# A change to a kernel

A Trainium2 kernel in Tile. Each change is traced through the code before it is run; then its result is given, and at the end why.

## The inputs

From the reference program:

~~~python
D_MODEL = 1024
BATCH = 1
SEQ = 1024
DEPTH = 1
N_MIXERS = 2
N_HGRN_LAYERS = (DEPTH + N_MIXERS - 1) // N_MIXERS
N_ATTN_LAYERS = (DEPTH - 1 + N_MIXERS - 1) // N_MIXERS
HGRN_HEAD_DIM = 128
HGRN_HEADS = D_MODEL // HGRN_HEAD_DIM
HGRN_CHUNK = 64
ATTN_HEADS = 16
ATTN_HEAD_DIM = D_MODEL // ATTN_HEADS
DILATED_GROUPS = ((128, 1), (512, 4), (2048, 16))
N_GROUPS = len(DILATED_GROUPS)
ATTN_BLOCK = 128
MLP_HIDDEN = 4 * D_MODEL
NORM_EPS = 1e-6
MIX_WIDTH = D_MODEL
CONV_WIDTH = MIX_WIDTH // 2
CONV_GROUPS = 8
CONV_K = 3
RET_WIDTH = MIX_WIDTH - CONV_WIDTH
RET_HEADS = 4
RET_HEAD_DIM = RET_WIDTH // RET_HEADS
RET_CHUNK = 128
ROPE_BASE = 10000.0
D_FF = 4 * D_MODEL
IN_COLS = 3 * CONV_WIDTH + 4 * RET_WIDTH
_drawn_inputs = setup_inputs
def setup_inputs(seed=0):
    out = dict(first_inputs(seed))
    for name, value in second_inputs(seed + 1).items():
        if name != "x":
            out[name + "_2"] = value
    return out
def setup_inputs(seed=0):
    import zlib
    import numpy as np
    out = dict(_drawn_inputs(seed))
    spreads = {}
    factors = {'hgrn_out_norm': 3.254, 'ret_norm_g_2': 3.215, 'norm_mlp': 2.721, 'conv_norm_g_2': 2.883}
    for name, (base, spread) in spreads.items():
        noise = np.random.default_rng([zlib.crc32(name.encode()), seed]).standard_normal(out[name].shape)
        drawn = base * np.exp(spread * noise) if base else spread * noise
        out[name] = __import__('jax').numpy.asarray(drawn.astype(out[name].dtype))
    for name, factor in factors.items():
        out[name] = (out[name] * factor).astype(out[name].dtype)
    return out
~~~

## The kernel

This version passes the check below. Parts that the changes do not touch are left out, as marked.

~~~python
from collections import defaultdict, deque
from contextlib import ExitStack
import numpy as np
import concourse.bacc as bacc
import concourse.bass as bass
import concourse.tile as tile
from concourse import mybir
from concourse.bass_utils import run_bass_kernel_spmd
F32 = mybir.dt.float32
F32R = mybir.dt.float32r
I32 = mybir.dt.int32
U8 = mybir.dt.uint8
AF = mybir.ActivationFunctionType
ALU = mybir.AluOpType
MUL, ADD, SUB, MAX = ALU.mult, ALU.add, ALU.subtract, ALU.max
AX = mybir.AxisListType
P = 128
T = 1024
D = 1024
KT = 8
HALF = 512
NCH = 8
EPS = 1e-6
HEAD_SCALE = float(np.float32(128.0) ** np.float32(-0.5))
N_SLOTS = 50
N_TMP = 8
N_LOOK = 2
N_SLABS = 204
FIRST_MLP, SECOND_MLP = 40, 140
MLP_SLABS = 64
SCAN_AT = (0, 0, 2, 5, 7, 8, 10, 12, 15, 16, 21, 24)
RETENTION_AT = (2, 4, 5, 5, 13, 14)
CONV_NORM_AT = (2, 4, 5)
CONV_SPLIT_AT = (50, 52, 54, 56)
GATE_AT = (0, 1)
INPUT_AT = (0, 0, 1, 4, 1, 3)
# ... lines 37 to 39 left out
LOAD_W_AT = (4, 3)
EIGHTH0_AT = (5, 12, 7, 15, 10, 17, 12, 15, 11, 17, 14, 18, 14, 18)
EIGHTH_AT = (15, 21, 13, 18, 20, 22, 21, 24, 22, 25, 25, 27, 26, 28)
HIDDEN_AT = (1, 0, 2)
RESIDUAL_AT = (5, 3)
TAIL_AT = (35, 37, 45, 43, 47, 49, 55, 55, 40, 48)
COMBINE_AT = (13, 18, 23, 23)
INPUT_BY = "GGVV"
# ... lines 48 to 51 left out
HIDDEN_BY = "GVVV"
EIGHTHS = (3, 0, 1, 2, 4, 5, 6)
STORED_SPLIT = ("one",)
B4 = (1, 4)
M_16, M_DIAG, M_N = 768, 896, 1152
C_IDENT, C_ONES = 0, 128
C_NMIX, C_NMLP, C_NFIN, C_LB, C_ONORM, C_N1, C_N2, C_FIN = (256 + 8 * i for i in range(8))
C_CW, C_CG, C_RG, C_ZETA, C_BLK = 320, 332, 336, 340, 344
C_N = 346
class Slots:
    def __init__(self, pool, n):
        self.pool = pool
        self.ready = deque(range(n))
        self.where = {}
        self.count = 0
    def get(self, name, dt=F32, shape=(P, T)):
        if not self.ready:
            raise RuntimeError(f"no slot is left for {name}")
        i = self.ready.popleft()
        self.count += 1
        t = self.pool.tile(list(shape), dt, tag=f"s{i}", name=f"{name}_{self.count}")
        self.where[id(t)] = (i, t, name)
        return t
    def put(self, *tiles):
        for t in tiles:
            self.ready.append(self.where.pop(id(t))[0])
class Kernel:
    def __init__(self, tc, ctx, x, w, consts, masks, tab, out):
        self.tc, self.nc = tc, tc.nc
        self.low = self.nc.vector
        self.x_dram, self.w_dram, self.c_dram = x, w, consts
        self.m_dram, self.tab_dram, self.out_dram = masks, tab, out
        cp = ctx.enter_context(tc.tile_pool(name="consts", bufs=1))
        self.cp = cp
        self.sm = ctx.enter_context(tc.tile_pool(name="small", bufs=2))
        self.tp = ctx.enter_context(tc.tile_pool(name="tmp", bufs=N_TMP))
        self.slots = Slots(ctx.enter_context(tc.tile_pool(name="slots", bufs=1)), N_SLOTS)
        self.acc = ctx.enter_context(tc.tile_pool(name="acc", bufs=4, space=bass.MemoryType.PSUM))
        self.ps2 = ctx.enter_context(tc.tile_pool(name="ps2", bufs=4, space=bass.MemoryType.PSUM))
        self.slot = 0
        self.plan = defaultdict(list)
        self.n = 0
        self.stage = {}
        self.split = {}
        self.next_load = 0
        self.next_split = 0
        self.next_use = 0
        self.look = N_LOOK
        self.apart = 0
        self.limit = FIRST_MLP
        self.dram = ctx.enter_context(tc.tile_pool(name="dram", bufs=1, space=bass.MemoryType.DRAM))
    def by(self, letters):
        return [{"G": self.nc.gpsimd, "V": self.nc.vector}[c] for c in letters]
    def nm(self, s):
        self.n += 1
        return f"{s}{self.n}"
    def tmp(self, shape=(P, HALF), dt=F32):
        return self.tp.tile(list(shape), dt, tag="tmp", name=self.nm("tmp"))
    def bank(self, shape=(P, HALF)):
        return self.ps2.tile(list(shape), F32, tag="ps2", name=self.nm("ps"))
    def accb(self):
        return self.acc.tile([P, HALF], F32, tag="acc", name=self.nm("acc"))
    def col(self, i, n=1):
        return self.cs[:, i:i + n]
    def at(self, delay, fn):
        self.plan[self.slot + delay].append(fn)
    def tick(self):
        while self.slot in self.plan:
            for fn in self.plan.pop(self.slot):
                fn()
        self.slot += 1
    def drain(self):
        while self.plan:
            self.tick()
    def load_next(self):
        i = self.next_load
        self.next_load += 1
        t = self.slots.get("w")
        self.nc.sync.dma_start(t, self.w_dram[i])
        self.stage[i] = t
    def load_to(self, n):
        while self.next_load < n:
            self.load_next()
    def split_next(self, apart=0):
        i = self.next_split
        self.next_split += 1
        st = self.stage.pop(i)
        hi, lo = self.split[i] = (self.slots.get("hi", F32R), self.slots.get("lo", F32R))
        self.nc.scalar.copy(hi, st)
        def low():
            self.low.tensor_tensor(lo, st, hi.bitcast(F32), op=SUB)
            self.slots.put(st)
        if apart:
            self.at(apart, low)
        else:
            low()
    def split_of(self, src):
        hi = self.slots.get("hi", F32R)
        lo = self.slots.get("lo", F32R)
        self.nc.scalar.copy(hi, src)
        self.low.tensor_tensor(lo, src, hi.bitcast(F32), op=SUB)
        return hi, lo
    def use(self, n=1):
        i = self.next_use
        self.next_use += n
        while self.next_split < min(i + n, self.limit):
            self.split_next()
        for _ in range(self.next_split, min(i + max(n, self.look + 1), self.limit)):
            self.at(1, lambda: self.split_next(self.apart))
        while self.next_load < min(i + max(n, self.look + 1) + 2, self.limit + 2):
            self.load_next()
        return [self.split.pop(j) for j in range(i, i + n)]
    def done(self, ws):
        for hi, lo in ws:
            self.slots.put(hi, lo)
    def mm3(self, ps, ah, al, bh, bl, start, stop):
        mm = self.nc.tensor.matmul
        mm(ps, lhsT=ah, rhs=bh, start=start, stop=False)
        mm(ps, lhsT=ah, rhs=bl, start=False, stop=False)
        mm(ps, lhsT=al, rhs=bh, start=False, stop=stop)
    def unit(self, w, src, half):
        hi, lo = w
        ps = self.accb()
        tk = slice(half * HALF, (half + 1) * HALF)
        for k in range(KT):
            xh, xl = src[k]
            c = slice(k * P, (k + 1) * P)
            self.mm3(ps, hi[:, c], lo[:, c], xh[:, tk], xl[:, tk], k == 0, k == KT - 1)
            if k == 3:
                self.tick()
        self.tick()
        return ps
    def unit_b(self, ws, src, pair, ps=None):
        if ps is None:
            ps = self.accb()
        for j in range(2):
            self.col_b(ws, src, 2 * pair + j, range(KT), ps[:, j * 256:(j + 1) * 256])
            self.tick()
        return ps
    def col_b(self, ws, src, t, ks, ps, ends=(0, KT - 1)):
        for k in ks:
            hi, lo = ws[k // 4]
            xh, xl = src[k]
            c = slice((k % 4) * 256, (k % 4 + 1) * 256)
            tk = slice(t * P, (t + 1) * P)
            self.mm3(ps, xh[:, tk], xl[:, tk], hi[:, c], lo[:, c], k == ends[0], k == ends[1])
    def rsqrt(self, ss, n, scale, square=False, engine=None):
        ve = engine or self.nc.vector
        ms = self.sm.tile([P, n], F32, tag=f"ms{n}", name=self.nm("ms"))
        z = self.sm.tile([P, n], F32, tag=f"z{n}", name=self.nm("z"), bufs=4)
        t = self.sm.tile([P, n], F32, tag=f"t{n}", name=self.nm("t"))
        dv = self.nc.vector
        dv.tensor_scalar(ms, ss, scale, EPS, op0=MUL, op1=ADD)
        dv.tensor_scalar(z.bitcast(I32), ms.bitcast(I32), -0.5, 1597463007.0, op0=MUL, op1=ADD)
        for _ in range(3):
            ve.tensor_tensor(t, z, z, op=MUL)
            if engine is None:
                ve.scalar_tensor_tensor(t, t, -0.5, ms, op0=MUL, op1=MUL)
                ve.scalar_tensor_tensor(z, t, 1.5, z, op0=ADD, op1=MUL)
            else:
                ve.tensor_tensor(t, t, ms, op=MUL)
                ve.tensor_scalar(t, t, -0.5, 1.5, op0=MUL, op1=ADD)
                ve.tensor_tensor(z, t, z, op=MUL)
        if square:
            ve.tensor_tensor(z, z, z, op=MUL)
        return z
    def square_in(self, xt, j, half, sqs, gain=1.0, engine=None, late=False):
        tk = slice(half * HALF, (half + 1) * HALF)
        if j == 0:
            self.nc.scalar.activation(sqs[:, tk], xt[:, tk], AF.Square, scale=gain)
            return lambda: None
        s = self.tmp()
        self.nc.scalar.activation(s, xt[:, tk], AF.Square, scale=gain)
        def add():
            (engine or self.nc.vector).tensor_tensor(sqs[:, tk], sqs[:, tk], s, op=ADD)
        return add if late else add()
    def split_x(self, xt, gain, u, half, late=False):
        tk = slice(half * HALF, (half + 1) * HALF)
        uh, ul = u
        self.nc.scalar.activation(uh[:, tk], xt[:, tk], AF.Copy, scale=gain)
        def low():
            self.nc.vector.scalar_tensor_tensor(ul[:, tk], xt[:, tk], gain, uh[:, tk].bitcast(F32), op0=MUL, op1=SUB)
        return low if late else low()
    def stats(self, sqs, chunks, ps=None):
        if ps is None:
            ps = self.bank()
        for c in chunks:
            t = slice(c * P, (c + 1) * P)
            self.nc.tensor.matmul(ps[:, c:c + 1], lhsT=sqs[:, t], rhs=self.col(C_ONES), start=True, stop=True)
        return ps
    def spread(self, z, n):
        b = self.tmp()
        bv = b.rearrange("p (c k) -> p c k", k=P)[:, :n]
        self.nc.vector.tensor_tensor(bv, self.ident[:, None, :].to_broadcast([P, n, P]),
                                     z[:, :, None].to_broadcast([P, n, P]), op=MUL)
        return b
    def turn(self, b, n=4):
        ps = self.bank()
        self.nc.tensor.matmul(ps[:, :n * P], lhsT=self.cs[:, C_ONES:C_ONES + P], rhs=b[:, :n * P], start=True, stop=True)
        return ps
    def norm_rows(self, sqs, half, rb, square=False, delay=2, then=None):
        ps = self.stats(sqs, range(4 * half, 4 * half + 4))
        z = self.rsqrt(ps[:, 4 * half:4 * half + 4], 4, 1.0 / D, square)
        b = self.spread(z, 4)
        def fin():
            pr = self.turn(b)
            self.nc.scalar.copy(rb[:, half * HALF:(half + 1) * HALF], pr)
            if then is not None:
                then()
        self.at(delay, fin)
        return z
    def hgrn_scan(self, h, qf, kr, f, v):
        nc, S = self.nc, self.slots
        mm, ve, po = nc.tensor.matmul, nc.vector, nc.gpsimd
        a = self.a_bufs[h % 2]
        a3 = a.rearrange("p (c t) -> p c t", t=P)
        ac = self.ac[:, h % 2 * 256:(h % 2 + 1) * 256]
        st = {"off": 0}
        def small(ps, rhs, n):
            for t in range(0, T, 32):
                r = t % P
                mm(ps[r:r + 32, t // P * n:(t // P + 1) * n], lhsT=kr[:, t:t + 32], rhs=rhs(t), start=True, stop=True)
            return ps[:, :NCH * n]
        def diag():
            ps = small(self.bank(), lambda t: qf[:, t:t + 32], 32)
            ve.copy_predicated(ac, self.masks[:, M_DIAG:M_N], ps)
            st["tots"] = S.get("tots")
# ... lines 279 to 305 left out
        def scores(i):
# ... lines 307 to 309 left out
            for t in range(0, T, 32):
                rv = st[i, t // HALF][:, :768].rearrange("p (v x) -> p v x", v=6)
                r, c, x = t % P, t // P * 8, t % HALF // 4
                mm(pv[r:r + 32, :, c:c + 8], lhsT=kr[:, t:t + 32], rhs=rv[:, :, x:x + 8], start=True, stop=True)
            def keep():
                mask = self.masks[:, i * 384:(i + 1) * 384].rearrange("p (v m b) -> p v m b", v=6, b=b)
                pm = ps.rearrange("p (v m b) -> p v m b", v=6, b=b)
                av = ac.rearrange("p (m j b) -> p j m b", j=4, b=b)
                for j, v0, v1 in ((1, 0, 3), (2, 3, 5), (3, 5, 6)):
                    ve.copy_predicated(av[:, j:], mask[:, v0:v1], pm[:, v0:v1])
            return keep
        def totals(i, tot):
            b = B4[i]
            n = T // (4 * b)
            tv = tot.rearrange("p (n j) -> p n j", j=4)
            e = self.tmp()
            ev = e[:, :2 * n].rearrange("p (n j) -> p n j", j=2)
            new = st["tots"][:, st["off"]:st["off"] + n]
            st["off"] += n
            ve.tensor_tensor(ev[:, :, 1], tv[:, :, 2], tv[:, :, 3], op=MUL)
            ve.tensor_tensor(ev[:, :, 0], tv[:, :, 1], ev[:, :, 1], op=MUL)
            ve.tensor_tensor(new, tv[:, :, 0], ev[:, :, 0], op=MUL)
            return new, ev
        def keys(i, tot, ev):
            b = B4[i]
            n = T // (4 * b)
            tv = tot.rearrange("p (n j) -> p n j", j=4)
            kv = kr.rearrange("p (n j b) -> p n j b", j=4, b=b)
            ve.tensor_tensor(kv[:, :, 0:2], kv[:, :, 0:2], ev[:, :, :, None].to_broadcast([P, n, 2, b]), op=MUL)
            ve.tensor_tensor(kv[:, :, 2], kv[:, :, 2], tv[:, :, 3:4].to_broadcast([P, n, b]), op=MUL)
        def level0():
            for half in range(2):
                queries(0, half, f)
            st["d1"], st["e0"] = totals(0, f)
        def level1():
            keep = scores(0)
            for half in range(2):
                advance(0, half, f)
                queries(1, half, st["d1"])
            keys(0, f, st["e0"])
            keep()
            st["tot"], st["e1"] = totals(1, st["d1"])
            S.put(f)
        def level2():
            keep = scores(1)
            for half in range(2):
                advance(1, half, st["d1"])
            keys(1, st["d1"], st["e1"])
            keep()
        def level(b):
# ... lines 360 to 368 left out
            else:
                av = a.rearrange("p (n two b) -> p n two b", two=2, b=b)
                nb = P // (2 * b)
                for c in range(NCH):
                    for j in range(nb):
                        r = slice(2 * b * j, 2 * b * j + b)
                        mm(ps[r, c * b:(c + 1) * b], lhsT=kv[:, c * nb + j, 0, :], rhs=qv[:, c * nb + j, 1, :],
                           start=True, stop=True)
                for j in range(nb):
                    r = slice(2 * b * j, 2 * b * j + b)
# ... lines 379 to 389 left out
        def krt():
            st["krt"] = t = S.get("krt")
            self.transpose7(kr, t, None)
            S.put(kr)
        def states():
            st["s"] = s = S.get("s")
            self.states7(st["krt"], v, s, lambda c: st["tot"][:, c:c + 1])
            S.put(st["krt"], st["tots"])
        def outs():
            st["o"] = self.outputs(a3, v, qf, st["s"])
            S.put(v, qf, st["s"])
            st["z"] = self.head_norm(st["o"])
        def scale():
            st["os"] = self.scaled_heads(*st["z"])
        def final():
            on = self.on[h] = S.get("on")
            self.turn_heads(st["os"], on, self.col(C_ONORM + h))
            S.put(st["os"])
# ... lines 408 to 414 left out
    def transpose7(self, src, dst, scale):
        for g in range(2):
            n = 4 - g
            ps = self.bank()
            for c in range(n):
                t = slice((4 * g + c) * P, (4 * g + c + 1) * P)
                self.nc.tensor.transpose(ps[:, c * P:(c + 1) * P], src[:, t], self.ident)
            o = dst[:, g * HALF:g * HALF + n * P]
            if scale is None:
                self.nc.scalar.copy(o, ps[:, :n * P])
            else:
                self.nc.scalar.activation(o, ps[:, :n * P], AF.Copy, scale=scale)
    def states7(self, kt, v, s, decay):
        nc = self.nc
        for g in range(2):
            n = 4 - g
            ps = self.bank()
            for c in range(n):
                t = slice((4 * g + c) * P, (4 * g + c + 1) * P)
                nc.tensor.matmul(ps[:, c * P:(c + 1) * P], lhsT=kt[:, t], rhs=v[:, t], start=True, stop=True)
            for c in range(n):
                i = 4 * g + c
# ... lines 437 to 442 left out
    def outputs(self, a3, v, qx, s):
        nc = self.nc
        banks = []
        for g in range(2):
            ps = self.bank()
            for c in range(4):
                i = 4 * g + c
                t = slice(i * P, (i + 1) * P)
                o = ps[:, c * P:(c + 1) * P]
                nc.tensor.matmul(o, lhsT=a3[:, i, :], rhs=v[:, t], start=True, stop=(i == 0))
                if i:
                    nc.tensor.matmul(o, lhsT=qx[:, t], rhs=s[:, t], start=False, stop=True)
            banks.append(ps)
        return banks
    def head_norm(self, banks):
        nc = self.nc
        ss = self.sm.tile([P, 8], F32, tag="ss8", name=self.nm("ss"))
        for g, ps in enumerate(banks):
            sq = self.tmp()
            nc.scalar.activation(sq, ps, AF.Square)
            nc.vector.tensor_reduce(ss[:, 4 * g:4 * g + 4], sq.rearrange("p (c v) -> p c v", v=P), axis=AX.X, op=ADD)
        return banks, self.rsqrt(ss, 8, 1.0 / 128, engine=nc.gpsimd)
    def scaled_heads(self, banks, z):
        nc = self.nc
        os_ = self.slots.get("os")
        for g, ps in enumerate(banks):
            nc.vector.tensor_tensor(os_[:, g * HALF:(g + 1) * HALF].rearrange("p (c v) -> p c v", v=P),
                                    ps.rearrange("p (c v) -> p c v", v=P),
                                    z[:, 4 * g:4 * g + 4, None].to_broadcast([P, 4, P]), op=MUL)
        return os_
    def turn_heads(self, os_, on, gain):
        for g in range(2):
            ps = self.bank()
            for c in range(4):
                t = slice((4 * g + c) * P, (4 * g + c + 1) * P)
                self.nc.tensor.transpose(ps[:, c * P:(c + 1) * P], os_[:, t], self.ident)
            self.nc.scalar.activation(on[:, g * HALF:(g + 1) * HALF], ps, AF.Copy, scale=gain)
    def times_rb(self, ps, half):
        z = self.tmp()
        self.nc.vector.tensor_tensor(z, ps, self.rb[:, half * HALF:(half + 1) * HALF], op=MUL)
        return z
    def gate(self, ps, half, on, yh, yl, done=None):
# ... lines 485 to 489 left out
        def product():
            nc.vector.tensor_tensor(z, sg, on()[:, tk], op=MUL)
            nc.scalar.copy(yh[:, tk], z)
        def low():
            nc.vector.tensor_tensor(yl[:, tk], z, yh[:, tk].bitcast(F32), op=SUB)
            if done is not None:
                done()
        self.at(GATE_AT[0], product)
        self.at(GATE_AT[1], low)
    def values(self, ps, pair, vs, zs):
        for j in range(2):
            self.values1(ps[:, j * 256:(j + 1) * 256], 2 * pair + j, vs, zs[pair // 2])
    def values1(self, ps, c, vs, z):
        for i in range(2):
            self.nc.scalar.activation(vs[i][:, c * P:(c + 1) * P], ps[:, i * P:(i + 1) * P],
                                      AF.Copy, scale=z[:, c % 4:c % 4 + 1])
    def run(self):
        nc, S = self.nc, self.slots
        self.cs = self.cp.tile([P, C_N], F32, name="cs")
# ... lines 509 to 512 left out
        def load_x(k, half):
            tk = slice(half * HALF, (half + 1) * HALF)
            nc.sync.dma_start(x[k][:, tk], self.x_dram[k, :, tk])
        def load_w(i, c0=0, n=HALF):
            c = slice((i % 2) * HALF + c0, (i % 2) * HALF + c0 + n)
            nc.sync.dma_start(wst[i // 2][:, c], self.w_dram[i // 2][:, c])
# ... lines 519 to 535 left out
        self.masks = self.cp.tile([P, M_N], U8, name="masks")
# ... lines 537 to 540 left out
        sm = self.cp
        lbx = self.col(C_LB, 8)
        e = sm.tile([P, 8], F32, name="lb_e")
        d = sm.tile([P, 8], F32, name="lb_d")
        self.lb = sm.tile([P, 8], F32, name="lb")
        self.omlb = sm.tile([P, 8], F32, name="omlb")
        self.c1 = sm.tile([P, 8], F32, name="c1")
        nc.vector.tensor_tensor(d, lbx, lbx, op=SUB)
        nc.scalar.activation(e, d, AF.Exp)
        self.a_bufs = [S.get("a") for _ in range(2)]
        self.ac = sm.tile([P, HALF], F32, name="ac")
        u = [(S.get("uh", F32R), S.get("ul", F32R)) for _ in range(KT)]
        sqs = S.get("sqs")
        self.rb = S.get("rb")
        self.on = [None] * 8
        zs = [None, None]
        vs = [S.get("v"), S.get("v")]
        ws = [(S.get("hi", F32R), S.get("lo", F32R)) for _ in range(2)]
        banks = [self.accb() for _ in range(4)]
        def split_w(k, n):
            hi, lo = ws[k // 4]
            c = slice((k % 4) * 256, (k % 4) * 256 + n)
            nc.scalar.copy(hi[:, c], wst[k // 4][:, c])
            nc.vector.tensor_tensor(lo[:, c], wst[k // 4][:, c], hi[:, c].bitcast(F32), op=SUB)
        for k in range(KT):
            if k == 0:
                split_w(0, 256)
            self.split_x(x[k], self.col(C_NMIX + k), u[k], 0)
            if k and (k == 1 or k % 2 == 0):
                split_w(k, 256 if k == 1 else 512)
            for t in range(4):
                self.col_b(ws, u, t, (k,), banks[t][:, :256])
        nc.vector.reciprocal(d, e)
        nc.vector.tensor_tensor(e, e, d, op=MUL)
        nc.vector.tensor_tensor(self.lb, e, e, op=SUB)
        nc.vector.tensor_scalar(self.omlb, self.lb, -1.0, 1.0, op0=MUL, op1=ADD)
        nc.vector.tensor_scalar(self.c1, self.omlb, HEAD_SCALE, None, op0=MUL)
        S.put(*wst)
        self.next_split = self.next_use = 2
        self.at(0, self.split_next)
        for k in range(KT):
            self.split_x(x[k], self.col(C_NMIX + k), u[k], 1)
        for k in range(KT):
            self.square_in(x[k], k, 0, sqs)
        bp = [self.bank() for _ in range(2)]
        self.unit_b(ws, u, 2, bp[0])
        self.col_b(ws, u, 6, range(KT), bp[1][:, :256])
        zs[0] = self.norm_rows(sqs, 0, self.rb, delay=0)
        for k in range(KT):
            self.square_in(x[k], k, 1, sqs, engine=nc.vector)
        for t in range(4):
            self.values1(banks[t], t, vs, zs[0])
        self.col_b(ws, u, 7, range(KT), bp[1][:, 256:])
        self.tick()
        self.blocks = sm.tile([P, P], F32R, name="blocks")
        def set_masks():
            copy = nc.scalar.copy
            for i in range(2):
                copy(self.masks[:, i * 384:(i + 1) * 384].rearrange("p (v c x) -> p v c x", v=6, x=8),
                     mf[:, i * 48:(i + 1) * 48].rearrange("p (v x) -> p v x", x=8)[:, :, None]
                     .to_broadcast([P, 6, NCH, 8]))
            copy(self.masks[:, M_16:M_DIAG].rearrange("p (c t) -> p c t", t=16),
                 mf[:, None, 96:112].to_broadcast([P, NCH, 16]))
            copy(self.masks[:, M_DIAG:].rearrange("p (c t) -> p c t", t=32),
                 mf[:, None, 112:144].to_broadcast([P, NCH, 32]))
            copy(self.blocks.rearrange("p (g f) -> p g f", g=2),
                 self.col(C_BLK, 2)[:, :, None].to_broadcast([P, 2, 64]))
            S.put(mf)
        self.at(2, set_masks)
        for a in (*self.a_bufs, self.ac):
            nc.gpsimd.memset(a, 0.0)
        def second_half():
            zs[1] = self.norm_rows(sqs, 1, self.rb, delay=1)
            for p in range(2):
                self.values(bp[p], 2 + p, vs, zs)
            S.put(*x, sqs)
        self.at(2, second_half)
        self.done(ws)
        for h in range(8):
            if h % 2 == 0 and h:
                vs = [S.get("v"), S.get("v")]
                ws = self.use(2)
                for p in range(4):
                    ps = self.unit_b(ws, u, p)
                    self.values(ps, p, vs, zs)
                self.done(ws)
            f, kr, qf = S.get("f"), S.get("kr"), S.get("qf")
            ws = self.use()
            for half in range(2):
                tk = slice(half * HALF, (half + 1) * HALF)
                ps = self.unit(ws[0], u, half)
                z = self.times_rb(ps, half)
                nc.scalar.activation(f[:, tk], z, AF.Sigmoid)
                nc.scalar.activation(kr[:, tk], z, AF.Sigmoid, scale=-1.0)
                nc.scalar.activation(f[:, tk], f[:, tk], AF.Identity, scale=self.omlb[:, h:h + 1],
                                     bias=self.lb[:, h:h + 1])
            self.done(ws)
            ws = self.use()
            for half in range(2):
                tk = slice(half * HALF, (half + 1) * HALF)
                ps = self.unit(ws[0], u, half)
                z = self.times_rb(ps, half)
                sg = self.tmp()
                nc.scalar.activation(sg, z, AF.Sigmoid)
                nc.vector.scalar_tensor_tensor(qf[:, tk], z, self.c1[:, h:h + 1], sg, op0=MUL, op1=MUL)
                if half == 1:
                    self.hgrn_scan(h, qf, kr, f, vs[h % 2])
            self.done(ws)
        y = []
        for j in range(8):
            ws = self.use()
            for half in range(2):
                ps = self.unit(ws[0], u, half)
                if half == 0:
                    y.append((S.get("yh", F32R), S.get("yl", F32R)))
                self.gate(ps, half, lambda j=j: self.on[j], *y[j],
                          done=(lambda j=j: S.put(self.on[j])) if half else None)
            self.done(ws)
        self.drain()
        S.put(*self.a_bufs, self.rb)
        for a in u:
            S.put(*a)
        sp, us, rb = self.project(y, self.x_dram, C_NMLP, True)
        self.gg = sm.tile([P, 8], F32, name="gg")
        nc.vector.tensor_tensor(self.gg, self.col(C_NFIN, 8), self.col(C_N1, 8), op=MUL)
        x, u, st = self.mlp(sp, us, rb, True)
        sp, us, rb = self.mixer2(x, u, st)
        self.mlp(sp, us, rb, False)
    PARTS = {"P1": ("A11", "B11"), "P2": ("A12", "B21"), "P3": ("S4", "B22"), "P4": ("A22", "T4"),
             "P5": ("S1", "T1"), "P6": ("S2", "T2"), "P7": ("S3", "T3")}
    def hilo(self, dst_hi, dst_lo, src):
        self.nc.scalar.copy(dst_hi, src)
        self.nc.vector.tensor_tensor(dst_lo, src, dst_hi.bitcast(F32), op=SUB)
    def expand(self, st, names, engines):
        S = self.slots
        H = HALF
        b0, b1 = slice(0, H), slice(H, 2 * H)
        e = engines
        def blocks(key, pair, tiles):
            for n, c in zip(pair, (b0, b1)):
                st[n] = (tiles[0][:, c], tiles[1][:, c])
            st[key] = tiles
        def two(key, src, pair):
            t = (S.get("hi", F32R), S.get("lo", F32R))
            self.hilo(t[0], t[1], src)
            blocks(key, pair, t)
        def one(key, src, name):
            t = S.get("hl", F32R)
            self.hilo(t[:, b0], t[:, b1], src)
            st[name] = (t[:, b0], t[:, b1])
            st[key] = (t,)
        if names == "A":
            def full():
                two("k_full", st["1"], ("A11", "A12"))
            def sums_f():
                f = st["f"] = S.get("f")
                e[0].tensor_tensor(f[:, b0], st["2"][:, b0], st["2"][:, b1], op=ADD)
                e[1].tensor_tensor(f[:, b1], f[:, b0], st["1"][:, b0], op=SUB)
            def sums_g():
                g = st["g"] = S.get("g")
                e[2].tensor_tensor(g[:, b0], st["1"][:, b0], st["2"][:, b0], op=SUB)
                e[3].tensor_tensor(g[:, b1], st["1"][:, b1], st["f"][:, b1], op=SUB)
            def split_f():
                two("k_f", st["f"], ("S1", "S2"))
                S.put(st["f"])
            def split_g():
                two("k_g", st["g"], ("S3", "S4"))
                S.put(st["g"])
            def single():
                one("k_one", st["2"][:, b1], "A22")
        else:
            def full():
                two("k_full", st["2"], ("B21", "B22"))
            def sums_f():
                f = st["f"] = S.get("f")
                e[0].tensor_tensor(f[:, b0], st["1"][:, b1], st["1"][:, b0], op=SUB)
                e[1].tensor_tensor(f[:, b1], st["2"][:, b1], f[:, b0], op=SUB)
            def sums_g():
                g = st["g"] = S.get("g")
                e[2].tensor_tensor(g[:, b0], st["2"][:, b1], st["1"][:, b1], op=SUB)
                e[3].tensor_tensor(g[:, b1], st["2"][:, b0], st["f"][:, b1], op=SUB)
            def split_f():
                two("k_f", st["f"], ("T1", "T2"))
                S.put(st["f"])
            def split_g():
                two("k_g", st["g"], ("T3", "T4"))
                S.put(st["g"])
            def single():
                one("k_one", st["1"][:, b0], "B11")
        def drop():
            S.put(st["1"], st["2"])
        return dict(full=full, sums_f=sums_f, sums_g=sums_g, split_f=split_f, split_g=split_g,
                    single=single, drop=drop)
    HID = {"one": ("B11", "B11"), "full": ("B21", "B22"), "f": ("T1", "T2"), "g": ("T3", "T4")}
    STEPS = ("full", "sums_f", "sums_g", "single", "split_f", "split_g")
    def expand_at(self, s, offsets, before=None):
        left = [4]
        def step(n):
            if n == "full" and before is not None:
                before()
            s[n]()
            if n not in ("split_f", "split_g"):
                left[0] -= 1
                if not left[0]:
                    s["drop"]()
        for n, o in zip(self.STEPS, offsets):
            self.at(o, lambda n=n: step(n))
    def prep_w(self, i, offsets, by):
        st = {}
        def before():
            st["1"], st["2"] = self.stage.pop(i), self.stage.pop(i + 1)
        self.expand_at(self.expand(st, "A", self.by(by)), offsets, before)
        return st
    ORDER = ("P1", "P2", "P3", "P5", "P6", "P7", "P4")
    W_FREE = {"P2": ("k_full",), "P6": ("k_f",), "P7": ("k_g",), "P4": ("k_one",)}
    B_FREE = {"P1": ("k_one",), "P3": ("k_full",), "P6": ("k_f",), "P4": ("k_g",)}
    def group(self, w, bs, c0, out, free, second=("P2", "P5", "P7")):
        for name in self.ORDER:
# ... lines 759 to 765 left out
            for sets, table in free:
                for key in table.get(name, ()):
                    for st in sets:
                        self.slots.put(*st[key])
            self.tick()
            out(name, ps)
    def project(self, y, x, gain, first):
# ... lines 773 to 775 left out
        sp = [self.dram.tile([P, T], F32, name=self.nm("xs"), tag=f"xs{j}") for j in range(KT)]
# ... lines 777 to 781 left out
        A, B = slice(0, HALF), slice(HALF, T)
        def scaled(j, st, name, tk=slice(0, T)):
            if name not in st:
                st[name] = S.get("us")
            nc.scalar.activation(st[name][:, tk], xs[j][:, tk], AF.Copy, scale=self.col(gain + j))
            if tk.stop == T:
                nc.sync.dma_start(sp[j], xs[j])
                S.put(xs[j])
        for kp in range(4):
            for j in (kp, kp + 4):
# ... lines 792 to 794 left out
                for half in range(2):
                    tk = (A, B)[half]
                    ps = self.unit(ws[0], y, half)
                    if j == 7 and half == 1:
                        break
# ... lines 800 to 810 left out
                def both(kp=kp):
                    scaled(kp, us[kp], "1")
                    scaled(kp + 4, us[kp], "2")
# ... lines 814 to 844 left out
        rb = S.get("rb")
        self.rb_ready = False
        part = []
        def stats_a():
            part.append(self.stats(sqs, range(4)))
        def stats_b():
            ps = self.stats(sqs, range(4, NCH), part.pop())
            z = self.rsqrt(ps[:, :NCH], NCH, 1.0 / D)
            S.put(sqs)
            b = [self.spread(z[:, 4 * h:4 * h + 4], 4) for h in range(2)]
            def fin():
                for h in range(2):
                    nc.scalar.copy(rb[:, h * HALF:(h + 1) * HALF], self.turn(b[h]))
                self.rb_ready = True
            self.at(2, fin)
        def rest():
            u["split_g"]()
            u["drop"]()
# ... lines 863 to 866 left out
    def mlp(self, sp, us, rb, first):
# ... lines 868 to 870 left out
        dram = lambda name, n: [self.dram.tile([P, T], F32, name=self.nm(name), tag=f"{name}{j}") for j in range(n)]
# ... lines 872 to 880 left out
        def load_hid(e, kp, name):
            st = eighth.setdefault(e, [{}, {}])[kp]
            src = parts[name][EIGHTHS[e] if name == "one" else 2 * EIGHTHS[e] + kp]
            if len(src) == 1:
                st[name] = S.get("h")
                nc.sync.dma_start(st[name], src[0])
# ... lines 887 to 904 left out
        def plan_hid(e, offsets):
            todo = [(0, "one"), (0, "full"), (1, "full"), (0, "f"), (1, "f"), (0, "g"), (1, "g")]
            for n, (kp, name) in enumerate(todo):
                self.at(offsets[2 * n], lambda kp=kp, name=name: load_hid(e, kp, name))
                self.at(offsets[2 * n + 1], lambda kp=kp, name=name: split_hid(e, kp, name))
        def load_x(g):
            for j in (g, g + 4):
                x[j] = S.get("x")
                nc.sync.dma_start(x[j], sp[j])
        waiting = []
        engines = self.by(HIDDEN_BY)
        def hidden(i):
            st = {}
            last = i >= 14
            A, B = slice(0, HALF), slice(HALF, T)
            def sum_of(n, dst, a, b):
                engines[n].tensor_tensor(dst, a, b, op=SUB)
            def done(r, h):
                if last:
                    save(hid[2 * (i - 14) + r], h, st[r][:, h * HALF:(h + 1) * HALF])
                    if (r, h) in ((0, 1), (1, 0)):
                        self.at(HIDDEN_AT[2], lambda: S.put(st.pop(r)))
                elif (r, h) == (0, 0):
                    save(parts["one"][i // 2], i % 2, st[0][:, A])
                elif (r, h) == (1, 1):
                    self.at(HIDDEN_AT[0], first)
                elif (r, h) == (1, 0):
                    self.at(HIDDEN_AT[1], second)
            def save(to, c, src):
                to = [t[:, c * HALF:(c + 1) * HALF] for t in to]
                if len(to) == 1:
                    nc.sync.dma_start(to[0], src)
                    return
                hi, lo = self.tmp(dt=F32R), self.tmp(dt=F32R)
                nc.scalar.copy(hi, src)
                def low():
                    v.tensor_tensor(lo, src, hi.bitcast(F32), op=SUB)
                    nc.sync.dma_start(to[0], hi.bitcast(F32))
                    nc.sync.dma_start(to[1], lo.bitcast(F32))
                self.at(HIDDEN_AT[2], low)
            def keep(name, src, halves):
                if len(parts[name][i]) == 1:
                    nc.sync.dma_start(parts[name][i][0], src)
                else:
                    for c in halves:
                        save(parts[name][i], c, src[:, c * HALF:(c + 1) * HALF])
            def first():
                f, g = st["f"], st["g"] = S.get("f"), S.get("g")
                sum_of(0, f[:, A], st[0][:, B], st[0][:, A])
                sum_of(1, f[:, B], st[1][:, B], f[:, A])
                sum_of(2, g[:, A], st[1][:, B], st[0][:, B])
                keep("f", f, (0, 1))
            def second():
                S.put(st[0])
                sum_of(3, st["g"][:, B], st[1][:, A], st["f"][:, B])
                keep("full", st[1], (0, 1))
                keep("g", st["g"], (0, 1))
                self.at(HIDDEN_AT[2], lambda: S.put(st[1], st["f"], st["g"]))
# ... lines 963 to 968 left out
                def finish():
                    v.scalar_tensor_tensor(t, t, 0.0, rb[:, tk], op0=MAX, op1=MUL)
                    nc.scalar.activation(t, t, AF.Square)
                    done(r, h)
# ... lines 973 to 1011 left out
        def sums(e, g):
# ... lines 1013 to 1015 left out
            A, B = slice(0, HALF), slice(HALF, T)
            own = {"P1": a[:, A], "P6": a[:, B], "P7": b[:, A], "P5": b[:, B]}
            res = {"P2": x[g][:, A], "P3": x[g][:, B], "P4": x[g + 4][:, A]}
            def out(name, ps):
                if name in own and e == 0:
                    nc.scalar.copy(own[name], ps)
                else:
                    t = own.get(name, res.get(name))
                    v.tensor_tensor(t, ps, t, op=ADD)
# ... lines 1025 to 1027 left out
        def tail_w(i):
            st = self.stage.pop(base2 + 28 + i)
            tail["ws"][i] = self.split_of(st)
            S.put(st)
        def tail_h(k):
            tail["hs"][k] = (S.get("hi", F32R), S.get("lo", F32R))
            for dst, src in zip(tail["hs"][k], hid[k]):
                nc.sync.dma_start(dst.bitcast(F32), src)
# ... lines 1036 to 1066 left out
    def combine(self, x, accs, g):
        S = self.slots
        v, p = self.nc.vector, self.nc.gpsimd
        a, b = accs[g]
        A, B = slice(0, HALF), slice(HALF, T)
        p1, u2, u3, p5 = a[:, A], a[:, B], b[:, A], b[:, B]
        x1, x2 = x[g], x[g + 4]
        def first():
            v.tensor_tensor(u2, u2, p1, op=ADD)
            v.tensor_tensor(u3, u3, u2, op=ADD)
            v.tensor_tensor(u2, u2, p5, op=ADD)
            v.tensor_tensor(p5, p5, u3, op=ADD)
        def second():
            v.tensor_tensor(x1, x1, a, op=ADD)
            p.tensor_tensor(x2, x2, b, op=ADD)
            S.put(a, b)
        return first, second
    def tail_unit(self, tail, j, tk, n):
        g = j % 4
        hi, lo = tail["ws"][2 * (g // 2) + j // 4]
        ps = self.accb()[:, :n]
        for k in range(4):
            xh, xl = tail["hs"][k]
            c0 = (k % 2) * HALF + (g % 2) * 256 + (k // 2) * P
            c = slice(c0, c0 + P)
            self.mm3(ps, hi[:, c], lo[:, c], xh[:, tk], xl[:, tk], k == 0, k == 3)
        self.tick()
        return ps
    def mlp_first_end(self, x, combine, tail, nxt):
# ... lines 1096 to 1103 left out
        for g in range(4):
# ... lines 1105 to 1109 left out
            for j in (g, g + 4):
                for half in range(2):
# ... lines 1112 to 1118 left out
                    for f in late:
                        f()
                    late = [self.split_x(x[j], self.gg[:, j:j + 1], un[j], half, True),
                            self.square_in(x[j], n, half, sqs, 1.0, nc.vector, True),
                            self.square_in(x[j], n, half, sqg, self.col(C_NFIN + j), None, True)]
                n += 1
            if g % 2:
# ... lines 1126 to 1130 left out
    def mlp_last(self, x, combine, tail):
# ... lines 1132 to 1135 left out
        for t0, n in ((0, 512), (512, 256), (768, 256)):
# ... lines 1137 to 1140 left out
            def store(j, tk=tk, n=n, st=st):
                o = self.tmp((P, n))
                nc.vector.scalar_tensor_tensor(o, x[j][:, tk], self.col(C_FIN + j), st["r"][:, :n], op0=MUL, op1=MUL)
                queue = nc.scalar if j % 2 and tk.stop == T else nc.sync
                queue.dma_start(self.out_dram[j, :, tk], o)
            def stat(t0=t0, m=m, st=st):
                ps = self.bank()
                for c in range(m):
                    mm(ps[:, c:c + 1], lhsT=sqs[:, t0 + c * P:t0 + (c + 1) * P], rhs=self.col(C_ONES),
                       start=True, stop=False)
                    mm(ps[:, c:c + 1], lhsT=st["sq"][:, c * P:(c + 1) * P], rhs=self.col(C_ONES),
                       start=False, stop=True)
                st["b"] = self.spread(self.rsqrt(ps[:, :m], m, 1.0 / D), m)
            def turn(m=m, st=st):
                st["r"] = self.turn(st["b"], m)
# ... lines 1156 to 1172 left out
    def mixer2(self, x, u, sqs):
# ... lines 1174 to 1181 left out
        def tables():
            for i, t in enumerate((cos, sin, dx)):
                nc.sync.dma_start(t, self.tab_dram[i])
        self.at(0, tables)
        def rotate(half):
            tk = slice(half * HALF, (half + 1) * HALF)
            for t in (cos, sin):
                nc.vector.tensor_tensor(t[:, tk], t[:, tk], rb[:, tk], op=MUL)
        def norms():
            z1 = self.rsqrt(ps1[:, :NCH], NCH, 1.0 / D)
            ps = self.stats(sqs[1], range(NCH), self.accb())
            m = self.sm.tile([P, NCH], F32, tag="m", name=self.nm("m"))
# ... lines 1194 to 1202 left out
        def fin(half):
            tk = slice(half * HALF, (half + 1) * HALF)
            nc.scalar.copy(rb[:, tk], self.turn(b[half][0]))
            nc.scalar.copy(rx[:, tk], self.turn(b[half][1]))
            rotate(half)
            if half == 1:
                for j in range(KT):
                    self.at(2 + j, lambda j=j: normed(j))
        def normed(j):
            nc.vector.scalar_tensor_tensor(x[j], x[j], self.col(C_NFIN + j), rx, op0=MUL, op1=MUL)
            nc.sync.dma_start(xn[j], x[j])
            S.put(x[j])
            if j == KT - 1:
                S.put(rx)
        xn = [self.dram.tile([P, T], F32, name=self.nm("xn"), tag=f"xn{j}") for j in range(KT)]
        vs = [S.get("v") for _ in range(4)]
        self.look = 3
        ws = self.use(2)
        banks = [self.bank() for _ in range(4)]
        order = (0, 4, 1, 5, 2, 6, 3, 7)
        for k in order:
            for t in range(4):
                self.col_b(ws, u, t, (k,), banks[t][:, :256], (order[0], order[-1]))
            if k >= 4:
                self.tick()
        ps1 = self.stats(sqs[0], range(NCH), self.accb())
        self.at(0, norms)
# ... lines 1230 to 1238 left out
        ws = self.use(2)
# ... lines 1240 to 1243 left out
        for h in range(4):
            q, k = S.get("q"), S.get("k")
            for dst in (q, k):
                ws = self.use()
                for half in range(2):
                    tk = slice(half * HALF, (half + 1) * HALF)
                    ps = self.unit(ws[0], u, half)
                    sw = self.tmp()
                    nc.scalar.copy(sw[:64], ps[64:])
# ... lines 1253 to 1260 left out
        def split_y(j):
            t = y[j]
            hi, lo = y[j] = (S.get("hi", F32R), S.get("lo", F32R))
            nc.scalar.copy(hi, t)
            def low():
                nc.vector.tensor_tensor(lo, t, hi.bitcast(F32), op=SUB)
                S.put(t)
            self.at(1, low)
        for i in range(4):
# ... lines 1270 to 1273 left out
            for part in range(3):
                ws = self.use()
                for half in range(2):
                    tk = slice(half * HALF, (half + 1) * HALF)
                    ps = self.unit(ws[0], u, half)
                    if part == 0:
                        nc.vector.tensor_tensor(cc[:, tk], ps, rb[:, tk], op=MUL)
# ... lines 1281 to 1295 left out
        for j in range(4):
            ws = self.use()
            for half in range(2):
                ps = self.unit(ws[0], u, half)
                if half == 0:
                    y[4 + j] = (S.get("yh", F32R), S.get("yl", F32R))
# ... lines 1302 to 1307 left out
        for a in u:
            S.put(*a)
        return self.project(y, xn, C_N2, False)
    def conv_norm(self, i, yc, half, y):
        nc, S = self.nc, self.slots
        tk = slice(half * HALF, (half + 1) * HALF)
        A, B = slice(0, HALF), slice(HALF, T)
# ... lines 1315 to 1320 left out
        def stat():
            ps = self.bank()
            nc.tensor.matmul(ps, lhsT=self.blocks, rhs=hi, start=True, stop=False)
            nc.tensor.matmul(ps, lhsT=self.blocks, rhs=lo, start=False, stop=True)
            dv.tensor_scalar(ms, ps, 1.0 / 64, EPS, op0=MUL, op1=ADD)
            dv.tensor_scalar(z.bitcast(I32), ms.bitcast(I32), -0.5, 1597463007.0, op0=MUL, op1=ADD)
            nc.vector.tensor_tensor(t, z, z, op=MUL)
            nc.vector.tensor_tensor(t, t, ms, op=MUL)
            nc.vector.tensor_scalar(t, t, -0.5, 1.5, op0=MUL, op1=ADD)
            nc.vector.tensor_tensor(z, t, z, op=MUL)
        def step():
            dv.tensor_tensor(t, z, z, op=MUL)
            dv.scalar_tensor_tensor(t, t, -0.5, ms, op0=MUL, op1=MUL)
            dv.scalar_tensor_tensor(z, t, 1.5, z, op0=ADD, op1=MUL)
        def fin():
            step()
            S.put(n2)
            dv.scalar_tensor_tensor(yc[:, tk], z, self.col(C_CG + i), yc[:, tk], op0=MUL, op1=MUL)
            S.put(n1, n3)
            y[i] = yc
# ... lines 1341 to 1343 left out
    def retention(self, h, q, k, v, dx):
# ... lines 1345 to 1348 left out
        def scores():
            a = st["a"] = S.get("a")
            dm = dx[:, h * P:(h + 1) * P]
            for g in range(2):
                ps = self.bank()
                for c in range(4):
                    t = slice((4 * g + c) * P, (4 * g + c + 1) * P)
                    nc.tensor.matmul(ps[:, c * P:(c + 1) * P], lhsT=k[:, t], rhs=q[:, t], start=True, stop=True)
                nc.vector.tensor_tensor(a[:, g * HALF:(g + 1) * HALF].rearrange("p (c t) -> p c t", t=P),
                                        ps.rearrange("p (c t) -> p c t", t=P),
# ... lines 1359 to 1364 left out
        def kt():
            st["kt"] = t = S.get("kt")
            self.transpose7(k, t, self.col(C_ZETA + h))
            S.put(k)
        def states():
            s = st["s"] = S.get("s")
            self.states7(st["kt"], v, s, lambda c: cd)
            S.put(st["kt"])
        def outs():
            o = self.outputs(st["a"].rearrange("p (c t) -> p c t", t=P), v, q, st["s"])
            S.put(v, q, st["s"], st["a"])
            st["z"] = self.head_norm(o)
        def scale():
            st["os"] = self.scaled_heads(*st["z"])
        def final():
            on = self.on[h] = S.get("on")
            self.turn_heads(st["os"], on, self.col(C_RG + h))
            S.put(st["os"])
# ... lines 1383 to 1391 left out
        for v, (src, dst) in enumerate(((0, 1), (1, 2), (2, 3), (0, 2), (1, 3), (0, 3))):
# ... lines 1393 to 1396 left out
    half = 64
# ... lines 1398 to 1415 left out
def slabs(w):
    return w.reshape(8, P, -1, P).transpose(2, 1, 0, 3).reshape(-1, P, 1024)
def slabs2(w):
    return w.reshape(2, 4, P, -1, 256).transpose(3, 0, 2, 1, 4).reshape(-1, P, 1024)
def kernel(**inputs):
# ... lines 1421 to 1430 left out
    def mlp(w1, w2):
        w2 = w2.reshape(8, 2, 2, P, 2, 2, 2, P)
        return list(slabs(w1)) + list(w2[[*EIGHTHS, 7]].transpose(0, 5, 4, 3, 2, 6, 1, 7).reshape(32, P, 1024))
# ... lines 1434 to 1454 left out
    xt = np.ascontiguousarray(a["x"][0].T).reshape(KT, P, T)
    nc = bacc.Bacc("TRN2", target_bir_lowering=False, num_devices=1, dynamic_dma_scratch_size=1024)
    arrays, args = {}, []
    for name, v in (("x", xt), ("w", w), ("consts", consts), ("masks", masks), ("tab", tab)):
        v = np.ascontiguousarray(v)
        arrays[f"in_{name}"] = v
        args.append(nc.dram_tensor(f"in_{name}", v.shape, mybir.dt.from_np(v.dtype), kind="ExternalInput").ap())
    args.append(nc.dram_tensor("out_y", (KT, P, T), F32, kind="ExternalOutput").ap())
# ... lines 1463 to 1470 left out
~~~

## The check

Each version is built for the chip and then run in the instruction-level simulator with its race detector on. The run must end, and the outputs must be finite and agree with the reference within bounds. A version can fail by a data race, a semaphore race, a deadlock, NaN or inf, wrong values, a read of memory that it has not written, or a refusal by the build. The simulator fills memory that was never written with NaN and refuses most reads of bytes that still belong to an earlier tile. Tile gives a tile its slot at its first write; tiles of one tag take their slots in the order in which the code first writes them, while other ready work may be reordered; a deadlock over slots is found when the kernel is built. The race detector takes semaphore waits and drains, with what follows from them, as order. Queue order serves between TensorE's matmuls and transposes, except in the row-tile case below; on another engine it does not order a compute instruction's write after an earlier compute instruction's read, whatever the distance. It also counts as data races, when nothing orders them, two engines on one PSUM bank and 32-partition quadrant, reads included; two matmuls from different row tiles of one tiling mode into one bank and quadrant; and two Pool instructions in which different Q7 cores both read or both write the same 16 partitions, the cores being counted from each operand's start partition. A wait on an engine's compute instruction covers its earlier compute instructions. Most reads of SBUF or PSUM bytes last written under another tensor's name are refused, padding included.

## Change 1, to the kernel above

~~~diff
--- before.py
+++ after.py
@@ -169,7 +169,7 @@
         mm(ps, lhsT=ah, rhs=bh, start=start, stop=False)
         mm(ps, lhsT=ah, rhs=bl, start=False, stop=False)
         mm(ps, lhsT=al, rhs=bh, start=False, stop=stop)
-    def unit(self, w, src, half):
+    def unit(self, w, src, half, end=True):
         hi, lo = w
         ps = self.accb()
         tk = slice(half * HALF, (half + 1) * HALF)
@@ -179,7 +179,8 @@
             self.mm3(ps, hi[:, c], lo[:, c], xh[:, tk], xl[:, tk], k == 0, k == KT - 1)
             if k == 3:
                 self.tick()
-        self.tick()
+        if end:
+            self.tick()
         return ps
     def unit_b(self, ws, src, pair, ps=None):
         if ps is None:
@@ -628,20 +629,22 @@
             ws = self.use()
             for half in range(2):
                 tk = slice(half * HALF, (half + 1) * HALF)
-                ps = self.unit(ws[0], u, half)
+                ps = self.unit(ws[0], u, half, False)
                 z = self.times_rb(ps, half)
                 nc.scalar.activation(f[:, tk], z, AF.Sigmoid)
                 nc.scalar.activation(kr[:, tk], z, AF.Sigmoid, scale=-1.0)
                 nc.scalar.activation(f[:, tk], f[:, tk], AF.Identity, scale=self.omlb[:, h:h + 1],
                                      bias=self.lb[:, h:h + 1])
+                self.tick()
             self.done(ws)
             ws = self.use()
             for half in range(2):
                 tk = slice(half * HALF, (half + 1) * HALF)
-                ps = self.unit(ws[0], u, half)
+                ps = self.unit(ws[0], u, half, False)
                 z = self.times_rb(ps, half)
                 sg = self.tmp()
                 nc.scalar.activation(sg, z, AF.Sigmoid)
+                self.tick()
                 nc.vector.scalar_tensor_tensor(qf[:, tk], z, self.c1[:, h:h + 1], sg, op0=MUL, op1=MUL)
                 if half == 1:
                     self.hgrn_scan(h, qf, kr, f, vs[h % 2])
~~~

### Trace

1. The diff by hunks.
 - `unit` gains `end=True`. With False its closing `self.tick()` is skipped. The matmuls and the tick at `k == 3` are unaltered.
 - Key/forget loop: `unit(..., False)`, then `times_rb`, three ScalarE activations into `f` and `kr`, then `self.tick()`. It touches the `acc` bank, `tmp`, `self.rb`, `f`, `kr`, and the order of planned work.
 - Query loop: `unit(..., False)`, `times_rb`, `sg` and its Sigmoid, then `self.tick()`, then the write of `qf` and `hgrn_scan`. It touches `acc`, two `tmp` tiles, `self.rb`, `qf`.

2. Tick count. Each unit still sees two ticks: one at `k == 3` and one afterwards. `hgrn_scan` is still called after the second, so its `at` delays start from the same slot number. Other callers of `unit` keep the default. The numbering is unaltered; what moves is planned work relative to `times_rb` and the activations.

3. Do `z` and `sg`, now live across a tick, block the `tmp` tag? The tag has `N_TMP = 8` slots. In the query loop planned functions may take `tmp` tiles before the `scalar_tensor_tensor` that releases `z` and `sg`. That instruction needs only `z`, `sg`, `self.c1` and `qf`, no new `tmp`. `advance` and `queries` are partly left out, so the number taken cannot be formed; the printed lines show no cycle.

4. PSUM. `ps` comes from `acc` with four buffers and is read by `times_rb` alone, now sooner in the code. `times_rb` runs on VectorE, which may take one PSUM input; the other input is `rb` in SBUF. No operand changes engine or memory.

5. Moved reads: who writes `self.rb` before `times_rb` reads it? Only `norm_rows`, in `fin`: `self.nc.scalar.copy(rb[:, half * HALF:(half + 1) * HALF], pr)`, planned by `self.at(delay, fin)`. The slots by hand, from `self.slot = 0`:
 - `self.unit_b(ws, u, 2, bp[0])` ticks twice, running slots 0 and 1; `slot` is 2.
 - `norm_rows(sqs, 0, self.rb, delay=0)` puts `fin` for columns 0–511 in plan[2]. The explicit `self.tick()` runs it; `slot` is 3.
 - `self.at(2, set_masks)` and `self.at(2, second_half)` go to plan[5].

6. First trip, h = 0, half 0. The tick at `k == 3` runs slot 3, leaving 4. Before the change, the closing tick ran slot 4 ahead of `times_rb`; now `times_rb(ps, 0)` comes first. It reads columns 0–511, written in slot 2. That half holds. The new tick then runs slot 4, leaving 5.

7. First trip, h = 0, half 1. The tick at `k == 3` runs slot 5: `set_masks`, then `second_half`. Inside it, `norm_rows(sqs, 1, self.rb, delay=1)` plans `fin`. `tick` increments `self.slot` only after its loop, so the entry lands in plan[5 + 1] = plan[6]. Previously the closing tick of `unit` ran slot 6 and emitted the copy into `rb[:, 512:1024]`, then `times_rb(ps, 1)` read it. Now `times_rb(ps, 1)` is emitted ahead of slot 6, so the read precedes the only write of those columns.

8. Could dependency tracking put the copy first? The copy appears later in the code, so it is ordered as a write after that read. The read of columns 512–1023 has no producer. The tile as a whole has a slot from its half-0 write, so the read is not held back.

9. What do those bytes hold? `self.rb = S.get("rb")` takes the front of a 50-entry queue; returned slots join its back. The gets printed before it are `a` twice, sixteen for `u`, and `sqs`; the allocation of `x`, `wst` and `mf` is left out. With those few named tiles `rb` lies inside the first 50, a slot with no earlier tile. Nothing wrote columns 512–1023, so the memory carries the NaN fill. Were the read let through, VectorE would multiply by it into `z`, then into `f` and `kr` through Sigmoid.

10. Later trips. For h = 0's query loop and every h after it, slot 6 has run, and `rb` is complete. `f`, `kr` and `qf` are complete before `hgrn_scan` plans their readers. Those places close.

11. Weighing. The certain fault is the h = 0, half 1 read of `rb[:, 512:1024]` before its first write; it holds on every schedule, being in emission order. The `tmp` pressure is only a possibility. The forecast is a failure by a read of memory never written.

Verdict before the run: it reads memory that it has not written, or goes out of bounds (chance of passing: 3 in 100).

### Result

The version read memory that it had not written, or went out of bounds.

~~~text
RuntimeError: Attempt to read data for sbuf tensor rb_34_146 (id: 47) accessed memory that's uninitialized
~~~

## Trying a fix

Step 7 found this fault. In `rb_34_146`, 34 is the `Slots` count, below 50, as step 9 expected. The repair can emit the copy into `rb[:, 512:]` during slot 5; `delay=0` does so and keeps every tick the change moved.

~~~diff
--- before.py
+++ after.py
@@ -612,5 +612,5 @@
             nc.gpsimd.memset(a, 0.0)
         def second_half():
-            zs[1] = self.norm_rows(sqs, 1, self.rb, delay=1)
+            zs[1] = self.norm_rows(sqs, 1, self.rb, delay=0)
             for p in range(2):
                 self.values(bp[p], 2 + p, vs, zs)
~~~

`tick` tests `self.slot in self.plan` again after its list, so `fin` runs in the slot 5 tick at `k == 3`, ahead of `times_rb(ps, 1)`. It takes one `ps2` bank and no slot, after `second_half` has emitted the last reads of `bp`. The turn matmul only moves earlier in the TensorE queue. What remains is `z` and `sg` living across a tick among 8 `tmp` slots, which the first fault could have hidden; that risk is small. Chance of passing: 93 in 100.

The patched version passed the check.

The run confirms the slot 5 placement of `fin`: `rb` is whole before `times_rb(ps, 1)`, and `z` and `sg` across a tick caused no deadlock. The first fault could not have hidden such a deadlock, as the try says: a deadlock over slots is found when the kernel is built, and the first version was built before its run stopped at the read of `rb`. The patch cures the fault and keeps every moved tick; it was not run on a chip. It gives up the slot between `spread` and the `turn` matmul. By the slot count, planning `second_half` with `self.at(1, ...)` would serve too, untested.

## Why change 1 failed

Tile orders what the code traces and cannot supply an absent producer: a copy traced after its reader is only a write that follows a read. Before the change, the closing `self.tick()` of `unit` protected these lines, since it ran slot 6 ahead of `times_rb`.

By the code a chip would be harmed too: it would multiply by whatever the slot held (not run).

The trace in hindsight. The forecast was right. Step 7 decided it, and its slots agree with the printed calls when recounted.

The message settles step 9, which rested partly on left-out allocations of `x`, `wst` and `mf`: `rb` did hold unwritten bytes. Step 3 left the `tmp` demand open because `advance` and `queries` are partly left out. The changed version was built and reached its run, so that demand caused no deadlock; the patched version keeps both changed loops and all their late ticks, and it passed. Step 10 is supported as well, since the patched version reads `rb` under the moved ticks in every head.

To carry over. When a change moves a tick past a read in a kernel that plans work by slot, count the slot of each planned writer that the read needs, in every trip and with care in the first, and check that the tick which runs it still precedes the read.
